# A change to a kernel

A Trainium2 kernel in Tile. Each change is traced through the code before it is run; then its result is given, and at the end why.

## The inputs

From the reference program:

~~~python
D_MODEL = 1024
BATCH = 1
SEQ = 256
DEPTH = 2
GRID_W = 64
CTX_LEN = 256
D_MIX = 1024
HEAD_DIM = 64
EPS = 1e-6
A_GROUPS = 4
A_WIDTH = A_GROUPS * HEAD_DIM
CHUNK = 128
B_HEADS = 8
B_KV_HEADS = 2
B_GROUP = B_HEADS // B_KV_HEADS
B_WIDTH = B_HEADS * HEAD_DIM
B_KV_WIDTH = B_KV_HEADS * HEAD_DIM
Q_BLOCK = 128
ATTN_SCALE = HEAD_DIM ** -0.5
ROPE_THETA = 10000.0
HALF_ROT = HEAD_DIM // 2
ROPE_FREQS = HALF_ROT // 2
C_HEADS = 4
C_WIDTH = C_HEADS * HEAD_DIM
M_CHUNK = 128
F_BIAS_LO = 3.0
F_BIAS_HI = 6.0
SPLIT_SIZES = (A_WIDTH, A_WIDTH, A_WIDTH,
               B_WIDTH, B_KV_WIDTH, B_KV_WIDTH, B_WIDTH,
               C_WIDTH, C_WIDTH, C_WIDTH, C_WIDTH, C_WIDTH, 4 * C_HEADS)
D_IN = 3 * A_WIDTH + 2 * B_WIDTH + 2 * B_KV_WIDTH + 5 * C_WIDTH + 4 * C_HEADS
N_MIXERS = 4
N_HEADS = D_MODEL // HEAD_DIM
RMS_EPS = 1e-6
NEG_INF = -1e30
ATTN_QBLOCK = 128
MOBA_BLOCK = 256
MOBA_TOPK = 3
MOBA_QCHUNK = 32
MLA_HEADS = N_HEADS
MLA_Q_LORA = 3 * D_MODEL // 8
def setup_inputs(seed=0):
    out = dict(first_inputs(seed))
    for name, value in second_inputs(seed + 1).items():
        if name != "x":
            out[name + "_2"] = value
    return out
def setup_inputs(seed=0):
    import zlib
    import numpy as np
    out = dict(_drawn_inputs(seed))
    spreads = {}
    factors = {'b_ada': 4.994,
     'g_norm': 6.622,
     'b_s': 8.0,
     'g_q': 8.0,
     'g_k': 8.0,
     'g_head': 8.0,
     'norm_mix_2': 5.507,
     'norm_final_2': 2.846,
     'b_q_norm_2': 8.0,
     'b_kv_norm_2': 8.0,
     'ffn_conv_b_2': 3.706}
    for name, (base, spread) in spreads.items():
        noise = np.random.default_rng([zlib.crc32(name.encode()), seed]).standard_normal(out[name].shape)
        drawn = base * np.exp(spread * noise) if base else spread * noise
        out[name] = jnp.asarray(drawn.astype(out[name].dtype))
    for name, factor in factors.items():
        out[name] = (out[name] * factor).astype(out[name].dtype)
    return out
~~~

## The kernel

This version passes the check below. Parts that the changes do not touch are left out, as marked.

~~~python
import math
from contextlib import ExitStack
import numpy as np
import concourse.bass as bass
import concourse.tile as tile
from concourse import mybir
from concourse._compat import with_exitstack
F32 = mybir.dt.float32
F32R = mybir.dt.float32r
AF = mybir.ActivationFunctionType
OP = mybir.AluOpType
AX = mybir.AxisListType
D = 1024
KT = 8
DFF = 2816
NF = 22
EPS = 1e-6
NEG = -1e30
SZ = [256, 256, 256, 512, 128, 128, 512, 256, 256, 256, 256, 256, 16]
OFF = np.concatenate([[0], np.cumsum(SZ)]).astype(int)
(AU, AV, AZ, BQ, BK, BV, BZ, CQ, CK, CV, CO, CZ, CG) = [int(o) for o in OFF[:-1]]
def _cols(*spans):
    return np.concatenate([np.arange(a, a + n) for a, n in spans])
GATE_ORDER = np.array([0, 1, 2, 3, 8, 9, 10, 11, 4, 5, 6, 7, 12, 13, 14, 15])
T_CHUNKS = [
# ... lines 26 to 30 left out
ADA_TILES = np.concatenate([[8 + 2 * q, 9 + 2 * q, 2 * q, 2 * q + 1] for q in range(4)] + [range(16, 24)])
FP_COLS = _cols((CO, 128), (CZ, 128), (CO + 128, 128), (CZ + 128, 128),
                (AU, 128), (AZ, 128), (AU + 128, 128), (AZ + 128, 128), (BZ, 512))
PLAN = {
# ... lines 35 to 44 left out
POOL_LO = {}
FWD = [2, 3, 0, 1]
BWD = [3, 2, 1, 0]
@with_exitstack
def tile_two_blocks(ctx: ExitStack, tc: tile.TileContext, A, out, dbg=None):
    nc = tc.nc
    V, S, G, PE = nc.vector, nc.scalar, nc.gpsimd, nc.tensor
    dbg = dbg or {}
    def tap(name, ap):
        if name in dbg:
            nc.sync.dma_start(dbg[name], ap)
    wpool = ctx.enter_context(tc.tile_pool(name="w", bufs=1))
    psum = ctx.enter_context(tc.tile_pool(name="psum", bufs=2, space=bass.MemoryType.PSUM))
    def bank(tag):
        return psum.tile([128, 512], F32, name=tag)
    base = ctx.enter_context(tc.tile_pool(name="base", bufs=1))
    first = ExitStack()
    consts = base
    def const(name):
        ap = A[name]
        t = consts.tile(list(ap.shape), F32, name="c_" + name)
        nc.sync.dma_start(t, ap)
        return t
    consts1 = first.enter_context(tc.tile_pool(name="consts1", bufs=1, side="right", reuse_waits="tile"))
    last_mm, last_tr, last_load = [None], [None], [None]
    def after(ins):
        return tc.issue_after(ins) if ins else ExitStack()
    def mm(o, lhsT, rhs, start=True, stop=True):
        last_mm[0] = PE.matmul(o, lhsT, rhs, start=start, stop=stop).ins
    last_row = {}
    def row(products, kind=None):
        for i, p in enumerate(products):
            with after(last_mm[0] if i else last_row.get(kind)):
                mm(*p)
        last_row[kind] = last_mm[0] if kind else None
    def load(t, src):
        last_load[0] = nc.sync.dma_start(t, src).ins
    def mm3(o, terms):
        n = len(terms)
        for i, (sh, sl, mh, ml) in enumerate(terms):
            mm(o, sh, mh, i == 0, False)
            mm(o, sl, mh, False, False)
            mm(o, sh, ml, False, i == n - 1)
    def stream(pieces, ncol, tiles, sh, sl, tags):
        ps = {t: bank(tag) for t, tag in zip(tiles, tags)}
        for i, w in enumerate(pieces):
            for t in tiles:
                stream_on(ps[t], i, w, ncol, t, sh, sl)
        return ps
    def stream_on(ps, i, piece, ncol, t, sh, sl):
        hi, lo = piece
        ts = slice(t * 128, t * 128 + 128)
        for j in range(2):
            k = 2 * i + j
            c = slice(j * ncol, (j + 1) * ncol)
            mm(ps[:, :ncol], sh[:, k, ts], hi[:, c], k == 0, False)
            mm(ps[:, :ncol], sl[:, k, ts], hi[:, c], False, False)
            mm(ps[:, :ncol], sh[:, k, ts], lo[:, c], False, k == KT - 1)
    def split(hi, lo, src, lo_eng=None):
        S.copy(hi, src)
        (lo_eng or V).tensor_tensor(lo, src, hi.bitcast(F32), op=OP.subtract)
    def w_load(src):
        st = wpool.tile([128, src.shape[-1]], F32, name="st", bufs=4)
        load(st, src)
        return st
    def w_split(st, on_pool):
        hi = wpool.tile(list(st.shape), F32R, name="wh", bufs=5)
        lo = wpool.tile(list(st.shape), F32R, name="wl", bufs=5)
        split(hi, lo, st, G if on_pool else V)
        return hi, lo
    def fetch(src, pieces, key=None):
        r, a = [], 0
        for i, p in enumerate(pieces):
            r.append(w_split(w_load(src[:, a:a + p]), str(i) in POOL_LO.get(key, "")))
            a += p
        assert a == src.shape[-1]
        return r
    x0 = consts1.tile([128, KT, 512], F32, name="xres")
# ... lines 123 to 125 left out
    def transpose(o, i):
        last_tr[0] = PE.transpose(o, i, ident[:i.shape[0], :i.shape[0]]).ins
    def col_bcast(o, col):
        transpose(o, col.to_broadcast([128, 128]))
    ones = consts.tile([128, 128], F32, name="ones")
    G.memset(ones, 1.0)
    nhalf = consts.tile([128, 16], F32, name="nhalf")
    G.memset(nhalf, -0.5)
    msk0 = consts.tile([128, 2, 128], F32, name="c_masks")
    consts = consts1
    def rsqrt_into(dst, ss, mean_scale, eps, tmp):
        n = dst.shape[-1]
        V.tensor_scalar(tmp, ss, mean_scale, eps, op0=OP.mult, op1=OP.add)
        G.tensor_tensor(dst, tmp, nhalf[:, :n], op=OP.pow)
    def xtile():
        return consts.tile([128, KT, 512], F32, name="xres")
    mods = {}
    def ada_mm(ps, i, st):
        h, i = divmod(i, 2)
        for u in range(4):
            r = slice(u * 32, u * 32 + 32)
            w = st[u // 2][:, u % 2 * 256:u % 2 * 256 + 256] if type(st) is list else st[:, u * 256:(u + 1) * 256]
            mm(ps[r, h * 256:(h + 1) * 256], s32[:, 4 * i + u, :], w, i == 0, i == 1)
    def ada_rows(l, j, ps):
        mod, gm = mods[l]
        rows = consts.tile([128, 512], F32, name="adarows", bufs=1)
        S.copy(rows, ps)
        pt = bank("tr")
        for i in range(4):
            transpose(pt[:, i * 128:(i + 1) * 128], rows[:, i * 128:(i + 1) * 128])
        jj = slice(j * 4, j * 4 + 4)
        V.reduce_sum(mod[:, jj, :], pt.rearrange("p (i u r) -> p i r u", u=4, r=32)[:, :, 0:2, :], axis=AX.X)
        V.tensor_tensor(mod[:, jj, :], mod[:, jj, :], bada[:, l, jj].unsqueeze(2).to_broadcast([128, 4, 2]), op=OP.add)
        if j < 4:
            gs = slice(j * 2, j * 2 + 2)
            V.scalar_tensor_tensor(gm[:, gs, :], mod[:, j * 4:j * 4 + 2, :], 1.0,
                                   gnorm[:, l, gs].unsqueeze(2).to_broadcast([128, 2, 2]), op0=OP.add, op1=OP.mult)
    def ada_src(l, j, i):
        return A["w_ada"][j - 4 if l == 0 else 2 + j, :, i * 1024:(i + 1) * 1024]
    def ada(l, j):
        ps = bank("acc")
        for i in range(4):
            ada_mm(ps, i, w_load(ada_src(l, j, i)))
        ada_rows(l, j, ps)
# ... lines 170 to 172 left out
    bada1 = consts.tile([128, 8], F32, name="bada1")
    G.tensor_scalar(bada1.rearrange("p (a b) -> p a b", b=2),
                    bada[:, 0, 0:16].rearrange("p (a b) -> p a b", b=4)[:, :, 0:2], 1.0, None, op0=OP.add)
    for l in range(2):
        mods[l] = (consts.tile([128, 24, 2], F32, name=f"mod{l}"), consts.tile([128, 8, 2], F32, name=f"gm{l}"))
    s32 = consts.tile([128, 8, 32], F32, name="s32")
    G.memset(s32, 0.0)
    with tc.tile_pool(name="ada", bufs=1, side="right", reuse_waits="tile") as sb:
        th = sb.tile([128, 8, 2], F32, name="sil_t")
        S.activation(th, c2, AF.Tanh, scale=0.5)
        V.scalar_tensor_tensor(th, th, 1.0, c2, op0=OP.add, op1=OP.mult)
        V.tensor_scalar(s32[:, :, 0:2], th, 0.5, None, op0=OP.mult)
    idle = bank("sc")
    for _ in range(34):
        mm(idle[:, 0:128], ones, ones)
    late = {}
    gsec = base.tile([128, 6, 8], F32, name="c_g_sec")
    def late_consts():
        nc.sync.dma_start(gsec, A["g_sec"])
        late["tri"] = const("tri")
        late["ropeq"] = const("rope_lat")
        late["bg"] = const("b_gates")
        late["gh"] = const("g_head")
        late["ends"] = const("ends")
        nc.sync.dma_start(msk0, A["masks"])
        mskp = consts.tile([128, 2, 128], F32, name="mskp")
        G.tensor_scalar(mskp[:, 0], msk0[:, 1], -1.0, None, op0=OP.mult)
        G.tensor_scalar(mskp[:, 1], msk0[:, 0], -1.0, None, op0=OP.mult)
        late["mskp"] = mskp
    class Squares:
        def __init__(self, n, sb, acc, sq, eps=EPS):
            self.n, self.sb, self.acc, self.sq, self.k, self.eps = n, sb, acc(), sq, 0, eps
            self.nt = n // 128
        def small(self, name):
            return self.sb.tile([128, self.nt], F32, name=name, bufs=2)
        def columns(self, acc, u):
            for t in range(self.nt):
                c = 2 * (u * self.nt + t)
                mm(self.ps[:, c:c + 2], acc[:, t * 128:(t + 1) * 128], ones[:, 0:2])
            return self.ps[:, 2 * u * self.nt:2 * (u + 1) * self.nt].rearrange("p (t u) -> p t u", u=2)[:, :, 0]
        def add(self, ap, scale=1.0):
# ... lines 214 to 227 left out
        def mean(self, dst):
            V.scalar_tensor_tensor(dst, self.columns(self.last, 1), 1.0 / D, self.head, op0=OP.mult, op1=OP.add)
        def rstd(self, name):
            rc, m = self.small(name), self.small("sqm")
            self.m = m
            self.mean(m)
            G.tensor_tensor(rc, m, nhalf[:, :self.nt], op=OP.pow)
            return rc
    def inv_rows(rr, cols):
        n = cols.shape[-1]
        rr = rr[:, :n * 64].rearrange("p (a b) -> p a b", b=64)
        V.reciprocal(cols, cols)
        V.tensor_copy(rr, cols.unsqueeze(2).to_broadcast([128, n, 64]))
        pt = bank("tr")
        for p in range(n // 2):
            transpose(pt[:, p * 128:(p + 1) * 128], rr[:, 2 * p:2 * p + 2, :].rearrange("p a b -> p (a b)"))
        return pt[:, :n * 64]
    def bcast4(rc):
        pb = bank("tr")
        for t in range(4):
            col_bcast(pb[:, t * 128:(t + 1) * 128], rc[:, t:t + 1])
        return pb
    mod_rows = {}
    def first_layer(l, ncx, x, rc):
# ... lines 252 to 255 left out
        sb = es.enter_context(tc.tile_pool(name=f"L{l}", bufs=1, side="right", reuse_waits="tile"))
        T2 = lambda: sb.tile([128, 512], F32, name="t2", bufs=5)
        TG = lambda: sb.tile([128, ntok], F32, name="tg", bufs=3)
# ... lines 259 to 261 left out
        xnh = xy.tile([128, KT, 512], F32R, name="xyh")
        xnl = xy.tile([128, KT, 512], F32R, name="xyl")
        def normed(k, t1, r):
            xf, t = T2(), T2()
            for hs in (((1,), (0,)) if l and k == 0 else ((0, 1),)):
                s = slice(hs[0] * 256, hs[-1] * 256 + 256)
                V.tensor_tensor(t[:, s], t1[:, s], r[:, s], op=OP.mult)
                for i in hs:
                    c = slice(i * 256, i * 256 + 256)
                    a = S.activation(xf[:, c], t[:, c], AF.Identity, scale=gm[:, k, i:i + 1],
                                     bias=mod[:, k + k // 2 * 2 + 2, i:i + 1]).ins
                V.tensor_copy(xnh[:, k, s], xf[:, s])
                V.tensor_tensor(xnl[:, k, s], xf[:, s], xnh[:, k, s].bitcast(F32), op=OP.subtract)
            return a
        gqk = sb.tile([128, 2, 2, 64], F32, name="c_g_qk")
        bsr = sb.tile([128, 2, 128], F32, name="c_b_s")
        ws = sb.tile([128, 4, 128], F32, name="c_w_s")
        def layer_consts():
            for t, n in ((gqk, "g_qk"), (bsr, "b_s"), (ws, "w_s")):
                nc.sync.dma_start(t, A[n][:, l])
        def fetch_t(ci):
            n = 2 * len(T_CHUNKS[ci])
            return fetch(A[f"w_in_t{ci}"][l], [n] * 4, f"t{l}{ci}")
        if l == 0:
            def ada_tiles(q):
                if q < 2:
                    return [wpool.tile([128, 1024], F32R, name=n, bufs=5).bitcast(F32) for n in ("wh", "wl") * 2]
                if q == 2:
                    return [sb.tile([128, 1024], F32R, name=n).bitcast(F32) for n in ("kh", "kl")] + \
                        [sb.tile([128, 1024], F32, name=n) for n in ("kx", "hsum")]
                t = sb.tile([128, 2, 1024], F32, name="qkT")
                return [t[:, 0], t[:, 1], sb.tile([128, 1024], F32R, name="qs", bufs=1).bitcast(F32),
                        sb.tile([128, 1024], F32, name="vn")]
            n1 = len(T_CHUNKS[1])
            wa, w1 = {}, []
            def load_a(k):
                if k % 2 == 0:
                    tiles = ada_tiles(k // 2)
                    wa[k], wa[k + 1] = tiles[:2], tiles[2:]
                for i, t in enumerate(wa[k]):
                    with after(last_load[0]):
                        load(t, A["w_ada0"][k, :, i * 1024:(i + 1) * 1024])
            def load_w(q):
                with after(last_load[0]):
                    w1.append(w_load(A["w_in_t1"][0, :, 2 * q * n1:2 * (q + 1) * n1]))
# ... lines 307 to 319 left out
            def st_d(k):
                ps = acc[k] = bank("acc")
                for i in range(2):
                    ada_mm(ps, i, wa[k][i])
            def st_s():
                acc["r"] = sq0.rstd("rcx")
            def st_b():
                pb = bcast4(acc["r"])
                S.copy(rb, pb)
            def st_l(k):
                rows = consts.tile([128, 512], F32, name="adarows", bufs=1)[:, :256]
# ... lines 331 to 347 left out
            def st_w(q):
                w1[q] = w_split(w1[q], False)
            def st_t(k):
                hi, lo = w1[k // 2]
                c = slice(k % 2 * n1, k % 2 * n1 + n1)
                for i, t in enumerate(order):
                    if k == 0:
                        pss1[t] = bank(("pv", "pv", "sc", "sc")[i])
                    ts = slice(t * 128, t * 128 + 128)
                    mm(pss1[t], xnh[:, k, ts], hi[:, c], k == 0, False)
                    mm(pss1[t], xnh[:, k, ts], lo[:, c], False, False)
                    mm(pss1[t], xnl[:, k, ts], hi[:, c], False, k == KT - 1)
# ... lines 360 to 371 left out
        for i, nm in enumerate("qk"):
            t = sb.tile([128, 2, 2, 64], F32, name="tab" + nm)
# ... lines 374 to 376 left out
        def t_chunk(ci, w, tiles):
            return stream(w, len(T_CHUNKS[ci]), tiles, xnh, xnl, ["acc", "acc", "sc", "sc"])
        def t_pairs(ci, w, tiles):
            for i in range(0, len(tiles), 2):
                pss = stream(w, len(T_CHUNKS[ci]), tiles[i:i + 2], xnh, xnl, ["acc", "acc"])
                for t in tiles[i:i + 2]:
                    yield t, pss[t]
        kx = sb.tile([128, 4, 256], F32, name="kx")
        gts = sb.tile([128, 4, 16], F32, name="gts")
        va = sb.tile([128, 4, 4, 65], F32, name="va")
        G.memset(va[:, :, :, 64:65], 1.0)
        vb = sb.tile([128, 4, 2, 64], F32, name="vb")
        kh = sb.tile([128, 2, 512], F32R, name="kh")
        kl = sb.tile([128, 2, 512], F32R, name="kl")
        qkT = sb.tile([128, 4, 4, 128], F32, name="qkT")
        vn = sb.tile([128, ntile, 256], F32, name="vn")
        QT = {}
        rq = sb.tile([128, 4, 8], F32, name="rq")
        def rope(dst, src, tab, nh, t, e1=V, e2=V):
            a = T2()[:, :nh * 64].rearrange("p (h d) -> p h d", d=64)
            b = T2()[:, :nh * 64].rearrange("p (h u w d) -> p h u w d", u=2, w=2, d=16)
            e1.tensor_tensor(a, src, tab[:, t, 0, :].unsqueeze(1).to_broadcast([128, nh, 64]), op=OP.mult)
            s5 = src.rearrange("p h (u w d) -> p h u w d", u=2, w=2)
            t4 = tab[:, t, 1, :].rearrange("p (u w d) -> p u w d", u=2, w=2)
            for w in range(2):
                for u in range(2):
                    e1.tensor_tensor(b[:, :, u, w, :], s5[:, :, u, 1 - w, :],
                                     t4[:, u, w, :].unsqueeze(1).to_broadcast([128, nh, 16]), op=OP.mult)
            e2.tensor_tensor(dst, a, b.rearrange("p h u w d -> p h (u w d)"), op=OP.add)
        pss = pss1 if l == 0 else t_chunk(1, fetch_t(1), order)
        for t in order:
# ... lines 408 to 413 left out
            ss = sb.tile([128, 2], F32, name="ssk", bufs=2)
            V.reduce_sum(ss, sq[:, :128].rearrange("p (h d) -> p h d", d=64), axis=AX.X)
            tm = sb.tile([128, 2], F32, name="tmk", bufs=2)
            rk = sb.tile([128, 2], F32, name="rk", bufs=2)
# ... lines 418 to 420 left out
            k2 = sb.tile([128, 2, 2, 64], F32, name="k2", bufs=2)
# ... lines 422 to 432 left out
        for t in oorder:
# ... lines 434 to 437 left out
            ss = sb.tile([128, 8], F32, name="ssq", bufs=2)
            V.reduce_sum(ss, sq.rearrange("p (h d) -> p h d", d=64), axis=AX.X)
            tm = sb.tile([128, 8], F32, name="tmq", bufs=2)
# ... lines 441 to 452 left out
            QT[t] = sb.tile([128, 512], F32, name="qo", bufs=ntile)
            S.copy(QT[t], pt)
        def chunk_k():
            for t, ps in t_pairs(0, fetch_t(0), order):
                S.activation(kx[:, t, :], ps[:, 0:256], AF.Copy, scale=0.125)
                V.tensor_tensor(gts[:, t, :], ps[:, 256:272], bg[:, l, :], op=OP.add)
                pt = bank("tr")
                for p in range(2):
                    transpose(pt[:, p * 128:(p + 1) * 128], kx[:, t, p * 128:(p + 1) * 128])
                S.copy(qkT[:, t, 2:4, :], pt[:, 0:256].rearrange("p (a b) -> p a b", b=128))
        b = sb.tile([128, 2, 4, 4], F32, name="bcum")
        R = sb.tile([128, 2, 4, 4], F32, name="R")
        Mc = sb.tile([128, 2, 4, 4], F32, name="Mc")
        ex = sb.tile([128, 4, 2, 4, 4], F32, name="ex")
        def gate_stats():
            li = sb.tile([128, 4, 8], F32, name="li")
            V.tensor_copy(li, gts[:, :, 0:8])
            f = gts[:, :, 8:16]
            nf = sb.tile([128, 4, 8], F32, name="nf")
            V.scalar_tensor_tensor(nf, f, -1.0, f, op0=OP.mult, op1=OP.min)
            ef = sb.tile([128, 4, 8], F32, name="ef")
            S.activation(ef, nf, AF.Exp)
            S.activation(ef, ef, AF.Ln, bias=1.0)
            lf = sb.tile([128, 4, 8], F32, name="lf")
# ... lines 477 to 483 left out
            bend = sb.tile([128, 4, 8], F32, name="bend")
# ... lines 485 to 488 left out
            for d in range(2):
# ... lines 490 to 495 left out
                Mr = sb.tile([4, 512], F32, name=f"Mr{d}")
                be = sb.tile([4, 8], F32, name=f"be{d}")
                V.tensor_copy(be, pe_[0:4, 0:8])
                mrow = sb.tile([4, 8], F32, name=f"mrow{d}")
# ... lines 500 to 516 left out
            Me = sb.tile([128, 2, 4, 4], F32, name="Me")
            V.tensor_copy(Me, pe2[:, 0:32].rearrange("p (d c h) -> p d c h", d=2, h=4))
            mp = sb.tile([128, 2, 4, 4], F32, name="mp")
# ... lines 520 to 529 left out
        def chunk_q():
            for t, ps in t_pairs(2, fetch_t(2), oorder):
# ... lines 532 to 542 left out
                mu = sb.tile([128, 4], F32, name="mu", bufs=2)
# ... lines 544 to 547 left out
                va_ = sb.tile([128, 4], F32, name="va_", bufs=2)
                V.reduce_sum(va_, u[:, 256:512].rearrange("p (h d) -> p h d", d=64), axis=AX.X)
                tm = sb.tile([128, 4], F32, name="tmv", bufs=2)
                rs = sb.tile([128, 4], F32, name="rsv", bufs=2)
# ... lines 552 to 555 left out
        def f_block(w):
            ps = bank("acc")
            hi, lo = w
            mm3(ps[:, :ntok], [(hi[:, k * 128:(k + 1) * 128], lo[:, k * 128:(k + 1) * 128],
                                xnh[:, k, :ntok], xnl[:, k, :ntok]) for k in range(KT)])
            return ps[:, :ntok]
        def silu2(dst, ps):
            th = TG()[:, :ntok]
            S.activation(th, ps, AF.Tanh, scale=0.5)
            V.scalar_tensor_tensor(dst, th, 1.0, ps, op0=OP.add, op1=OP.mult)
        gh4 = sb.tile([128, 2], F32, name="gh4")
        G.tensor_scalar(gh4, gh[:, l, :], 0.25, None, op0=OP.mult)
        hsum = sb.tile([128, ntile, 256], F32, name="hsum")
        Cst = [[sb.tile([128, 130], F32, name=f"C{d}{p}") for p in range(2)] for d in range(2)]
# ... lines 570 to 574 left out
        def scores(c):
            ps = [bank("sc"), bank("sc")]
            row([(ps[q][:, p * 128:(p + 1) * 128], qkT[q * 64:q * 64 + 64, c, 2 + p, :], qkT[q * 64:q * 64 + 64, c, p, :])
                 for p in range(2) for q in (1, 0)], "scores")
            return ps
        HP = [0, 2, 1, 3]
        def rstep(i, d):
            c = (FWD if d == 0 else BWD)[i]
            emit = ncx or c < 2
            if emit:
# ... lines 585 to 590 left out
                for h in range(4):
                    s = slice(h * 128, (h + 1) * 128)
                    S.activation(ag[:, s], ag[:, s], AF.Exp, scale=-1.0, bias=R[:, d, c, HP[h]:HP[h] + 1])
                sps = scores(c)
                for q in range(2):
                    s = slice(q * 256, q * 256 + 256)
                    V.tensor_tensor(ag[:, s], ag[:, s], sps[q][:, :256], op=OP.mult)
                pa = bank("pv")
                for h in range(4):
                    mm(pa[:, h * 65:(h + 1) * 65], ag[:, HP[h] * 128:(HP[h] + 1) * 128], va[:, c, h, :])
                a3 = pa[:, :260].rearrange("p (h d) -> p h d", d=65)
                n3 = sb.tile([128, 4, 65], F32, name="n3", bufs=2)
                if i:
                    pb_ = bank("pv")
                    for p in range(2):
                        mm(pb_[:, p * 130:(p + 1) * 130], qkT[:, c, p, :], Cst[d][p])
                    V.tensor_tensor(n3, pb_[:, :260].rearrange("p (h d) -> p h d", d=65),
                                    ex[:, 0, d, c, :].unsqueeze(2).to_broadcast([128, 4, 65]), op=OP.mult)
# ... lines 609 to 611 left out
                den = sb.tile([128, 4], F32, name="den", bufs=2)
                V.scalar_tensor_tensor(den, n3[:, :, 64], -1.0, n3[:, :, 64], op0=OP.mult, op1=OP.max)
                V.tensor_tensor(den, den, ex[:, 3, d, c, :], op=OP.max)
                V.reciprocal(den, den)
                h3 = hsum[:, c, :].rearrange("p (h d) -> p h d", d=64)
                db = den.unsqueeze(2).to_broadcast([128, 4, 64])
                if c not in done:
                    V.tensor_tensor(h3, n3[:, :, 0:64], db, op=OP.mult)
                    done[c] = 1
# ... lines 621 to 624 left out
            if i < 3:
                wv = sb.tile([128, 4, 65], F32, name="wv", bufs=2)
                G.tensor_tensor(wv, va[:, c], ex[:, 2, d, c, :].unsqueeze(2).to_broadcast([128, 4, 65]), op=OP.mult)
                pu = bank("pv")
                row([(pu[h % 2 * 64:h % 2 * 64 + 64, h // 2 * 65:h // 2 * 65 + 65], kx[:, c, h * 64:(h + 1) * 64], wv[:, h, :])
                     for h in range(4)])
                for h in range(4):
                    p, q = h // 2, h % 2
                    r = slice(q * 64, q * 64 + 64)
                    u = pu[r, p * 65:p * 65 + 65]
                    cs = Cst[d][p][r, q * 65:q * 65 + 65]
# ... lines 636 to 640 left out
        def head_norm(c):
            h3 = hsum[:, c, :].rearrange("p (h d) -> p h d", d=64)
            sq = T2()[:, :256]
            S.activation(sq, hsum[:, c, :], AF.Square)
            ss = sb.tile([128, 4], F32, name="ssh", bufs=2)
            V.reduce_sum(ss, sq.rearrange("p (h d) -> p h d", d=64), axis=AX.X)
            tm = sb.tile([128, 4], F32, name="tmh", bufs=2)
            rs = sb.tile([128, 4], F32, name="rsh", bufs=2)
            rsqrt_into(rs, ss, 1.0 / 64, EPS, tm)
            V.tensor_tensor(h3, h3, rs.unsqueeze(2).to_broadcast([128, 4, 64]), op=OP.mult)
        def y_c(c):
            pt = bank("tr")
            for p in range(2):
                transpose(pt[:, p * 128:(p + 1) * 128], hsum[:, c, p * 128:(p + 1) * 128])
            for p in range(2):
                gg = gate[:, 6 + p, c * 128:(c + 1) * 128]
                V.scalar_tensor_tensor(gg, pt[:, p * 128:(p + 1) * 128], gh4[:, p:p + 1], gg, op0=OP.mult, op1=OP.mult)
        obs, att = {}, {}
        def attend(t, i):
            keys = slice(0, 512) if t < 2 else slice(256, 512)
            ktl = [0, 1, 2, 3] if t < 2 else [2, 3]
            nk = 128 * len(ktl)
            j, p = divmod(i, 2)
            if i == 0:
                qs = sb.tile([128, 2, 512], F32R, name="qs", bufs=1 if ncx else 2)
                for u in range(2):
                    own, oth = slice(u * 64, u * 64 + 64), slice(64 - u * 64, 128 - u * 64)
                    S.copy(qs[own, u, :], QT[t][own, :])
                    V.tensor_tensor(qs[oth, u, :], QT[t][own, :], qs[own, u, :].bitcast(F32), op=OP.subtract)
                obs[t] = sb.tile([128, 512], F32, name="qo", bufs=ntile)
                att[t] = qs, sb.tile([128, 8], F32, name="dn", bufs=2), {}
            qs, dn, po = att[t]
            if p == 0:
                po[j] = bank("pv")
            PT = []
            for u in range(2):
                h = 2 * i + u
                c = slice(i * 128, (i + 1) * 128)
                ps = bank("sc")
                mm(ps[:, :nk], qs[:, u, c], kh[:, j, keys], True, False)
                mm(ps[:, :nk], qs[:, u, c], kl[:, j, keys], False, True)
                nb = sb.tile([128, 1], F32, name="nb", bufs=4)
                V.reduce_max(nb, ps[:, :nk], axis=AX.X, negate=True)
                P = sb.tile([128, 512], F32, name="P", bufs=2)
                S.activation(P[:, :nk], ps[:, :nk], AF.Exp, bias=nb, accum_out=dn[:, h:h + 1])
                pt = bank("tr")
                for k in range(len(ktl)):
                    transpose(pt[:, k * 128:(k + 1) * 128], P[:, k * 128:(k + 1) * 128])
                PT.append(sb.tile([128, 512], F32, name="PT", bufs=3))
                S.copy(PT[u][:, :nk], pt[:, :nk])
            row([(po[j][u * 64:u * 64 + 64, p * 128:(p + 1) * 128], vb[:, kt, j, :], PT[u][:, k * 128:(k + 1) * 128],
                  k == 0, k == len(ktl) - 1) for k, kt in enumerate(ktl) for u in (1, 0)])
            if p:
                oj = obs[t][:, j * 256:(j + 1) * 256]
                S.copy(oj, inv_rows(T2(), dn[:, j * 4:j * 4 + 4]))
                V.tensor_tensor(oj, po[j][:, :256], oj, op=OP.mult)
        def y_b(t):
            gg = gate[:, 2:6, t * 128:(t + 1) * 128]
            V.scalar_tensor_tensor(gg, obs[t].rearrange("p (a b) -> p a b", b=128), 0.5, gg, op0=OP.mult, op1=OP.mult)
# ... lines 700 to 719 left out
        def g_mlp(p):
            ps = bank("sc")
            row([(ps[q * 64:q * 64 + 64, c * 128:(c + 1) * 128], vn[:, c, (2 * p + q) * 64:(2 * p + q + 1) * 64],
                  ws[:, 2 * p + q, :]) for c in range(ntile) for q in range(2)])
            sv = TG()[:, :ntok]
            V.tensor_tensor(sv.rearrange("p (c t) -> p c t", t=128), ps[:, :ntok].rearrange("p (c t) -> p c t", t=128),
                            bsr[:, p, :].unsqueeze(1).to_broadcast([128, ntile, 128]), op=OP.add)
            V.scalar_tensor_tensor(gate[:, p, :], sv, 0.25, gate[:, p, :], op0=OP.mult, op1=OP.mult)
        y, korder, wo = [], [], []
        def y_split(k):
            if not y:
                wo.append(fetch(A["w_out"][l, 0], [1024, 1024], f"w{l}0"))
                y.extend(xy.tile([128, KT, 512], F32R, name=n) for n in ("xyh", "xyl"))
            split(y[0][:, k, :ntok], y[1][:, k, :ntok], gate[:, k, :])
            korder.append(k)
        steps = {"a": attend, "k": chunk_k, "s": gate_stats, "q": chunk_q, "r": rstep, "g": gates, "d": ada,
                 "n": head_norm, "m": g_mlp, "c": y_c, "b": y_b, "y": y_split}
# ... lines 737 to 739 left out
        wo = wo[0]
        xo = xtile() if ncx else x
        if ncx:
            sqs = Squares(ntok, consts, TG, TG)
        else:
            gsq = consts.tile([128, 8, 2], F32, name="gsq")
            G.memset(gsq[:, :, 0], 1.0)
            G.tensor_tensor(gsq[:, :, 1], gsec[:, 0], gsec[:, 0], op=OP.mult)
            epst = consts.tile([128, 2], F32, name="epst")
            G.memset(epst[:, 0:1], EPS)
            G.memset(epst[:, 1:2], 0.0)
            psq = [bank("pv") for _ in range(2)]
            g01 = consts.tile([128, 8], F32, name="g01")
            G.tensor_tensor(g01, gsec[:, 0], gsec[:, 1], op=OP.mult)
            hh, hl = yh[:, :, 256:512], yl[:, :, 256:512]
        if ncx:
            gt = {4: ada_tiles(2), 5: ada_tiles(3), 3: []}
            for n, m in (("qo", ntile), ("PT", 3), ("P", 1)):
                gt[3] += [sb.tile([128, 512], F32, name=n, bufs=m if n != "P" else 2) for _ in range(m)]
            for j in (4, 5):
                for i in range(4):
                    load(gt[j][i], ada_src(1, j, i))
            for k in range(8):
                load(gt[3][k], A["w_ada"][5, :, k * 512:(k + 1) * 512])
            gt[3] = [gt[3][2 * i:2 * i + 2] for i in range(4)]
        for i in range(4):
            w = wo
            wo = fetch(A["w_out"][l, i + 1], [1024, 1024], f"w{l}{i + 1}") if i < 3 else None
            for q in range(2):
# ... lines 769 to 771 left out
                mm3(ps[:, :ntok], [(hi[:, k * 128:(k + 1) * 128], lo[:, k * 128:(k + 1) * 128],
                                    yh[:, k, :ntok], yl[:, k, :ntok]) for k in korder])
                if ncx:
                    xr = TG()
                    nc.sync.dma_start(xr, A["xc"][:, fb, :])
# ... lines 777 to 794 left out
            def left_mm(j):
                pa[j] = bank(("acc", "acc", "sc")[j - 3])
                for i in range(4):
                    ada_mm(pa[j], i, gt[j][i])
# ... lines 799 to 811 left out
        q = consts.tile([128, 2, 2], F32, name="rq2")
# ... lines 813 to 815 left out
        rr = consts.tile([128, 2, 2], F32, name="rr2c")
# ... lines 817 to 819 left out
    negs = consts.tile([4, 128], F32, name="negs")
    V.memset(negs, NEG)
    def gelu2(dst, ps, tmp):
        S.activation(tmp, ps, AF.Square, scale=math.sqrt(0.044715 * math.sqrt(2 / math.pi)))
        V.scalar_tensor_tensor(tmp, tmp, math.sqrt(2 / math.pi), ps, op0=OP.add, op1=OP.mult)
        S.activation(tmp, tmp, AF.Tanh)
        V.scalar_tensor_tensor(dst, tmp, 1.0, ps, op0=OP.add, op1=OP.mult)
    xy = first.enter_context(tc.tile_pool(name="xy", bufs=1, side="right", reuse_waits="tile"))
    x, rc = first_layer(0, True, x0, None)
    tap("x1", x)
    rc0, hh1, hl1, rc = first_layer(1, False, x, rc)
    tap("x2", x)
    consts = ctx.enter_context(tc.tile_pool(name="consts2", bufs=1, reuse_waits="tile"))
# ... lines 833 to 836 left out
    h = consts.tile([128, KT, 256], F32, name="hres")
    cmask = consts.tile([128, 256], F32, name="cmask")
# ... lines 839 to 841 left out
    class Norm:
        def __init__(self, gi):
            self.gi = gi
            self.sq = Squares(256, hp, lambda: hp.tile([128, 256], F32, name="nacc"),
                              lambda: hp.tile([128, 256], F32, name="nsq", bufs=2))
            if gi < 5:
                self.hh = hp.tile([128, KT, 256], F32R, name="hh", bufs=1)
                self.hl = hp.tile([128, KT, 256], F32R, name="hl", bufs=1)
            else:
                self.hg = hp.tile([128, KT, 256], F32, name="hg", bufs=1)
        def add(self, k):
            if self.gi < 5:
                g = gsec[:, self.gi, k:k + 1]
                S.activation(self.hh[:, k, :], h[:, k, :], AF.Copy, scale=g)
                V.scalar_tensor_tensor(self.hl[:, k, :], h[:, k, :], g, self.hh[:, k, :].bitcast(F32),
                                       op0=OP.mult, op1=OP.subtract)
            self.sq.add(h[:, k, :])
            if self.gi == 5:
                S.activation(self.hg[:, k, :], h[:, k, :], AF.Copy, scale=gsec[:, 5, k:k + 1])
        def rstd(self):
            return self.sq.rstd("nrc")
    def rows_of(sb, rc, name="nrb"):
        pb = bank("tr")
        for t in range(2):
            col_bcast(pb[:, t * 128:(t + 1) * 128], rc[:, t:t + 1])
        rb = sb.tile([128, 256], F32, name=name, bufs=1)
        S.copy(rb, pb[:, :256])
        return rb
    def scores_of(qT, kT, *heads):
        ps = [bank("sc") for _ in heads]
        hp_ = list(zip(heads, ps))
        row([(p[:, 0:128], qT(hd, 0), kT(hd, 0, 128)) for hd, p in hp_[::-1]] +
            [(p[:, 128:384], qT(hd, 1), kT(hd, 0, 256)) for hd, p in hp_[::-1]], "heads")
        return dict(hp_)
    def weights_of(sb, ps, hd, dn, scale, bufs):
        d0 = hd // 2 * 4 + hd % 2
        sm = sb.tile([128, 384], F32, name="sm", bufs=2)
        nb = sb.tile([128, 2], F32, name="nb2", bufs=3)
        V.tensor_tensor_reduce(out=sm[:, 0:128], in0=ps[:, 0:128], in1=cmask[:, 128:256], op0=OP.add,
                               op1=OP.min, scale=-scale, scalar=3e38, accum_out=nb[:, 0:1])
        V.tensor_tensor_reduce(out=sm[:, 128:384], in0=ps[:, 128:384], in1=cmask, op0=OP.add,
                               op1=OP.min, scale=-scale, scalar=3e38, accum_out=nb[:, 1:2])
        S.activation(sm[:, 0:128], sm[:, 0:128], AF.Exp, scale=-1.0, bias=nb[:, 0:1], accum_out=dn[:, d0:d0 + 1])
        S.activation(sm[:, 128:384], sm[:, 128:384], AF.Exp, scale=-1.0, bias=nb[:, 1:2], accum_out=dn[:, d0 + 2:d0 + 3])
        pt = bank("tr")
        for i in range(3):
            transpose(pt[:, i * 128:(i + 1) * 128], sm[:, i * 128:(i + 1) * 128])
        PT = sb.tile([128, 384], F32, name="PT2", bufs=bufs)
        if hd % 2:
            V.tensor_copy(PT, pt[:, :384])
        else:
            S.copy(PT, pt[:, :384])
        return PT
    def values_of(PTs, va, g0):
        po = bank("pv")
        come = [hd for hd in PTs if g0 <= hd < g0 + 4]
        for p in sorted(range(2), key=lambda p: max(come.index(g0 + 2 * p + u) for u in range(2))):
            us = sorted(range(2), key=lambda u: -come.index(g0 + 2 * p + u))
            row([(po[u * 64:u * 64 + 64, p * 256 + t * 128:p * 256 + (t + 1) * 128], va[:, kt, g0 + 2 * p + u, :],
                  PTs[g0 + 2 * p + u][:, i * 128:(i + 1) * 128], kt == 0, kt == t)
                 for t, kt, i in ((0, 0, 0), (1, 0, 1), (1, 1, 2)) for u in us])
        return po
    def out_heads(sb, po, dn, oh, ol, g):
        pt = inv_rows(sb.tile([128, 512], F32, name="rr2", bufs=1), dn[:, 8 * g:8 * g + 8])
        o = sb.tile([128, 2, 256], F32, name="ov", bufs=2)
        of = o.rearrange("p a b -> p (a b)")
        S.copy(of, pt)
        V.tensor_tensor(of, po, of, op=OP.mult)
        split(oh[:, 2 * g:2 * g + 2, :], ol[:, 2 * g:2 * g + 2, :], o)
    def w_o_proj(name, src, oh, ol, first, nrm):
        w = first
        for i in range(4):
            nxt = fetch(src[i + 1], [1024, 1024], f"{name}{i + 1}") if i < 3 else None
# ... lines 915 to 923 left out
    def moba(hh, hl, rc):
        es = ExitStack()
        sb = es.enter_context(tc.tile_pool(name="moba", bufs=1, reuse_waits="tile"))
        tab = sb.tile([128, 2, 2, 64], F32, name="mtab")
        for t in range(2):
            V.tensor_scalar(tab[:, t], rope2[:, t], rc[:, t:t + 1], None, op0=OP.mult)
        va = sb.tile([128, 2, 16, 64], F32, name="mva")
        dn = sb.tile([128, 32], F32, name="mdn")
        QT = sb.tile([128, 8, 256], F32, name="mQT")
        KTt = sb.tile([128, 8, 256], F32, name="mKT")
        def fetch_q(i):
            return fetch(A["a_w_qkv"][i], [1024] * 4, f"q{i}")
        qT = lambda hd, t: QT[(hd % 2) * 64:(hd % 2) * 64 + 64, hd // 2, t * 128:(t + 1) * 128]
        kT = lambda hd, a, b_: KTt[(hd % 2) * 64:(hd % 2) * 64 + 64, hd // 2, a:b_]
        def project(i, w):
            kind, half = ((0, 0), (1, 0), (0, 1), (1, 1), (2, 0), (2, 1))[i]
            pss = stream(w, 512, [0, 1], hh, hl, ["sc", "sc"] if i == 1 else ["acc", "acc"])
            for t in range(2):
                ps = pss[t]
                p3 = ps.rearrange("p (h d) -> p h d", d=64)
                if kind == 2:
                    S.activation(va[:, t, half * 8:half * 8 + 8, :], p3, AF.Copy, scale=rc[:, t:t + 1])
                    continue
                a = sb.tile([128, 8, 64], F32, name="ra", bufs=2)
                b = sb.tile([128, 8, 64], F32, name="rb", bufs=2)
# ... lines 949 to 958 left out
                S.copy(dst[:, half * 4:half * 4 + 4, t * 128:(t + 1) * 128], pt.rearrange("p (a b) -> p a b", b=128))
        PTs, ov, sc = {}, {}, {}
        w = {i: fetch_q(i) for i in range(2)}
        def proj(i):
            project(i, w.pop(i))
            w[i + 2] = fetch_q(i + 2) if i < 4 else fetch(A["a_w_o"][0], [1024, 1024], "m0") if i == 4 else None
        def residual():
            rb0 = rows_of(sb, rc0)
            for k in range(KT):
                V.scalar_tensor_tensor(h[:, k, :], x[:, k, 0:256], gsec[:, 0, k:k + 1], rb0, op0=OP.mult, op1=OP.mult)
            tap("h0", h)
        def weights(hd):
            pair = hd & ~1
            if pair not in sc:
                sc.update(scores_of(qT, kT, pair, pair + 1))
            PTs[hd] = weights_of(sb, sc[hd], hd, dn, 0.125, 16)
        def values(g):
            ov[g] = values_of(PTs, va, 4 * g)
        steps = {"p": proj, "x": residual, "h": weights, "v": values}
        plan, late_ = PLAN["moba"].split("|")
        for f_ in plan.split():
            steps[f_[0]](*([int(f_[1:])] if f_[1:] else []))
        first.close()
        nonlocal hp
        hp = ctx.enter_context(tc.tile_pool(name="hp", bufs=2, side="right", reuse_waits="tile"))
        sb2 = es.enter_context(tc.tile_pool(name="moba2", bufs=1, side="right", reuse_waits="tile"))
        oh = sb2.tile([128, 8, 256], F32R, name="moh")
        ol = sb2.tile([128, 8, 256], F32R, name="mol")
# ... lines 987 to 994 left out
    def mla(nrm):
        es = ExitStack()
        sb = es.enter_context(tc.tile_pool(name="mla", bufs=1, reuse_waits="tile"))
# ... lines 998 to 1001 left out
        cqT = [sb.tile([128, 3, 256], F32R, name=n) for n in ("cqh", "cql")]
        ckT = [sb.tile([128, 2, 256], F32R, name=n) for n in ("ckh", "ckl")]
        krT = sb.tile([32, 256], F32, name="krT")
        rq = sb.tile([128, 2], F32, name="lrq")
        rkv = sb.tile([128, 2], F32, name="lrkv")
        em = sb.tile([128, 2], F32, name="lr2")
        V.tensor_scalar(em, nrm.sq.m, EPS, None, op0=OP.mult)
        def lora_rstd(ps, n, t, dst):
            sq = sb.tile([128, 384], F32, name="lsq", bufs=1)
            ss = sb.tile([128, 2], F32, name="lss", bufs=2)
            S.activation(sq[:, :n], ps[:, :n], AF.Square, accum_out=ss[:, 0:1])
            rsqrt_into(dst, ss[:, 0:1], 1.0 / n, em[:, t:t + 1], ss[:, 1:2])
# ... lines 1014 to 1016 left out
        for t in range(2):
            ps = pss[t]
            lora_rstd(ps, 256, t, rkv[:, t:t + 1])
            cc = sb.tile([128, 384], F32, name="lcc", bufs=2)
            S.copy(cc[:, 0:256], ps[:, 0:256])
            k1 = sb.tile([128, 32], F32, name="lk1", bufs=2)
            k2 = sb.tile([128, 32], F32, name="lk2", bufs=2)
# ... lines 1024 to 1037 left out
        for t in range(2):
            ts = slice(t * 128, t * 128 + 128)
            ck = sb.tile([128, 2, 128], F32, name="lck", bufs=2)
# ... lines 1041 to 1045 left out
        for t in range(2):
            ps = pss[t]
            lora_rstd(ps, 384, t, rq[:, t:t + 1])
            cc = sb.tile([128, 384], F32, name="lcc", bufs=2)
# ... lines 1050 to 1058 left out
        K96 = sb.tile([96, 16, 256], F32, name="K96")
# ... lines 1060 to 1064 left out
        def keys_of(i):
            hi, lo = wk[i // 4]
            c0 = (i % 4) * 256
            ps = bank(("acc", "pv")[kn[0] % 2])
            kn[0] += 1
            mm3(ps[:, :256], [(hi[:, c0 + k * 128:c0 + (k + 1) * 128], lo[:, c0 + k * 128:c0 + (k + 1) * 128],
                               ckT[0][:, k, :], ckT[1][:, k, :]) for k in range(2)])
            S.copy(K96[0:64, 2 * i, :], ps[0:64, :256])
            V.tensor_copy(K96[0:64, 2 * i + 1, :], ps[64:128, :256])
        tab = sb.tile([128, 2, 2, 32], F32, name="ltab")
        for t in range(2):
            V.tensor_scalar(tab[:, t], rope3[:, t], rq[:, t:t + 1], None, op0=OP.mult)
        Q96 = sb.tile([96, 16, 256], F32, name="Q96")
        oh = sb.tile([128, 8, 256], F32R, name="loh")
        ol = sb.tile([128, 8, 256], F32R, name="lol")
        qT = lambda hd, t: Q96[:, hd, t * 128:(t + 1) * 128]
        kT = lambda hd, a, b_: K96[:, hd, a:b_]
        va = sb.tile([128, 2, 16, 64], F32, name="lva")
        dn = sb.tile([128, 32], F32, name="ldn")
        def values(i, w):
            hi, lo = w
            for t in range(2):
                ts = slice(t * 128, t * 128 + 128)
                ps = bank("acc")
                mm3(ps, [(ckT[0][:, k, ts], ckT[1][:, k, ts], hi[:, k * 512:(k + 1) * 512], lo[:, k * 512:(k + 1) * 512])
                         for k in range(2)])
                S.copy(va[:, t, i * 8:i * 8 + 8, :], ps.rearrange("p (h d) -> p h d", d=64))
        def queries(i):
            for t in range(2):
# ... lines 1094 to 1097 left out
                qc = sb.tile([128, 4, 96], F32, name="qc", bufs=2)
                S.activation(qc[:, :, 0:64], p3[:, :, 0:64], AF.Copy, scale=rq[:, t:t + 1])
                q2 = sb.tile([128, 4, 32], F32, name="q2", bufs=2)
# ... lines 1101 to 1109 left out
        PTs, ov = {}, {}
        wv, wo = [], []
        def queries_w(i):
            queries(i)
            if i < 2:
                wq.append(fetch(A["b_w_uq"][i + 2], [384] * 3, f"u{i + 2}"))
            elif i == 2:
                wv.extend(fetch(A["b_w_uv"], [1024, 1024], "v"))
            else:
                wo.append(fetch(A["b_w_o"][0], [1024, 1024], "n0"))
        def weights(hd):
            PTs[hd] = weights_of(sb, scores_of(qT, kT, hd)[hd], hd, dn, scale, 12)
        def value_heads(g):
            ov[g] = values_of(PTs, va, 4 * g)
# ... lines 1124 to 1132 left out
    def ffn(l, nrm):
        es = ExitStack()
        sb = es.enter_context(tc.tile_pool(name=f"ffn{l}", bufs=1, reuse_waits="tile"))
# ... lines 1136 to 1138 left out
        ah = sb.tile([128, NF, 256], F32R, name="ah")
        al = sb.tile([128, NF, 256], F32R, name="al")
        def fetch_d(fb):
            a = A["w_dn"][l, fb]
            return fetch(a[:, :2048], [1024, 1024]) + fetch(a[:, 2048:], [768])
        for f in range(NF):
# ... lines 1145 to 1153 left out
            gn = sb.tile([128, 258], F32, name="gn", bufs=3)
# ... lines 1155 to 1157 left out
            t0 = sb.tile([128, 256], F32, name="t0", bufs=3)
# ... lines 1159 to 1162 left out
            ur = sb.tile([128, 256], F32, name="ur", bufs=3)
# ... lines 1164 to 1193 left out
    rb = hp.tile([128, 256], F32, name="nacc")
# ... lines 1195 to 1199 left out
def _fp(a):
    return a.reshape(-1, 128, a.shape[-1]).transpose(1, 0, 2)
def _kpack(w):
    k, n = w.shape
    return w.reshape(k // 128, 128, n).transpose(1, 0, 2).reshape(128, -1)
def _blocks(w, bw=128):
    n = w.shape[1]
    return np.stack([_kpack(w[:, i:i + bw]) for i in range(0, n, bw)])
def _pairs(b):
    return b.reshape(b.shape[0] // 2, 2, 128, -1).transpose(0, 2, 1, 3).reshape(b.shape[0] // 2, 128, -1)
# ... lines 1210 to 1224 left out
    def tab(cos, sin):
        t = np.stack([cos, sin], 1).astype(f)
        return t.reshape(2, 128, 2, -1).transpose(1, 0, 2, 3)
# ... lines 1228 to 1278 left out
def kernel(**inputs):
# ... lines 1280 to 1283 left out
    aps = {n: nc.dram_tensor(n, a.shape, mybir.dt.from_np(a.dtype), kind="ExternalInput").ap()
           for n, a in arrays.items()}
    out = nc.dram_tensor("out_0_dram", (128, 8, 256), F32, kind="ExternalOutput").ap()
# ... lines 1287 to 1292 left out
~~~

## The check

Each version is built for the chip and then run in the instruction-level simulator with its race detector on. The run must end, and the outputs must be finite and agree with the reference within bounds. A version can fail by a data race, a semaphore race, a deadlock, NaN or inf, wrong values, a read of memory that it has not written, or a refusal by the build. The simulator fills memory that was never written with NaN and refuses most reads of bytes that still belong to an earlier tile. Tile gives a tile its slot at its first write; tiles of one tag take their slots in the order in which the code first writes them, while other ready work may be reordered; a deadlock over slots is found when the kernel is built. The race detector takes semaphore waits and drains, with what follows from them, as order. Queue order serves between TensorE's matmuls and transposes, except in the row-tile case below; on another engine it does not order a compute instruction's write after an earlier compute instruction's read, whatever the distance. It also counts as data races, when nothing orders them, two engines on one PSUM bank and 32-partition quadrant, reads included; two matmuls from different row tiles of one tiling mode into one bank and quadrant; and two Pool instructions in which different Q7 cores both read or both write the same 16 partitions, the cores being counted from each operand's start partition. A wait on an engine's compute instruction covers its earlier compute instructions. Most reads of SBUF or PSUM bytes last written under another tensor's name are refused, padding included.

## Change 1, to the kernel above

~~~diff
--- before.py
+++ after.py
@@ -141,11 +141,14 @@
         return consts.tile([128, KT, 512], F32, name="xres")
     mods = {}
     def ada_mm(ps, i, st):
+        row(ada_products(ps, i, st, i % 2 == 0))
+    def ada_products(ps, i, st, first):
         h, i = divmod(i, 2)
+        r = []
         for u in range(4):
-            r = slice(u * 32, u * 32 + 32)
             w = st[u // 2][:, u % 2 * 256:u % 2 * 256 + 256] if type(st) is list else st[:, u * 256:(u + 1) * 256]
-            mm(ps[r, h * 256:(h + 1) * 256], s32[:, 4 * i + u, :], w, i == 0, i == 1)
+            r.append((ps[u * 32:u * 32 + 32, h * 256:(h + 1) * 256], s32[:, 4 * i + u, :], w, first, not first))
+        return r
     def ada_rows(l, j, ps):
         mod, gm = mods[l]
         rows = consts.tile([128, 512], F32, name="adarows", bufs=1)
@@ -164,8 +167,9 @@
         return A["w_ada"][j - 4 if l == 0 else 2 + j, :, i * 1024:(i + 1) * 1024]
     def ada(l, j):
         ps = bank("acc")
-        for i in range(4):
-            ada_mm(ps, i, w_load(ada_src(l, j, i)))
+        for i in (0, 2):
+            a, b = [w_load(ada_src(l, j, i + u)) for u in range(2)]
+            row(ada_products(ps, i + 1, b, True) + ada_products(ps, i, a, False))
         ada_rows(l, j, ps)
     c2 = const("cvec")
     bada = const("b_ada")
@@ -669,9 +673,7 @@
                     V.tensor_tensor(qs[oth, u, :], QT[t][own, :], qs[own, u, :].bitcast(F32), op=OP.subtract)
                 obs[t] = sb.tile([128, 512], F32, name="qo", bufs=ntile)
                 att[t] = qs, sb.tile([128, 8], F32, name="dn", bufs=2), {}
-            qs, dn, po = att[t]
-            if p == 0:
-                po[j] = bank("pv")
+            qs, dn, PTs = att[t]
             PT = []
             for u in range(2):
                 h = 2 * i + u
@@ -686,14 +688,20 @@
                 pt = bank("tr")
                 for k in range(len(ktl)):
                     transpose(pt[:, k * 128:(k + 1) * 128], P[:, k * 128:(k + 1) * 128])
-                PT.append(sb.tile([128, 512], F32, name="PT", bufs=3))
+                PT.append(sb.tile([128, 512], F32, name="PT", bufs=3 if ncx else 4))
                 S.copy(PT[u][:, :nk], pt[:, :nk])
-            row([(po[j][u * 64:u * 64 + 64, p * 128:(p + 1) * 128], vb[:, kt, j, :], PT[u][:, k * 128:(k + 1) * 128],
-                  k == 0, k == len(ktl) - 1) for k, kt in enumerate(ktl) for u in (1, 0)])
+            PTs[p] = PT
+            if p == 0:
+                PTs["o"] = bank("pv") if ncx else None
+            if p or ncx:
+                po = PTs["o"] = PTs["o"] or bank("pv")
+                row([(po[u * 64:u * 64 + 64, q * 128:(q + 1) * 128], vb[:, kt, j, :], PTs[q][u][:, k * 128:(k + 1) * 128],
+                      k == 0, k == len(ktl) - 1)
+                     for q in ((p,) if ncx else (1, 0)) for k, kt in enumerate(ktl) for u in (1, 0)])
             if p:
                 oj = obs[t][:, j * 256:(j + 1) * 256]
                 S.copy(oj, inv_rows(T2(), dn[:, j * 4:j * 4 + 4]))
-                V.tensor_tensor(oj, po[j][:, :256], oj, op=OP.mult)
+                V.tensor_tensor(oj, po[:, :256], oj, op=OP.mult)
         def y_b(t):
             gg = gate[:, 2:6, t * 128:(t + 1) * 128]
             V.scalar_tensor_tensor(gg, obs[t].rearrange("p (a b) -> p a b", b=128), 0.5, gg, op0=OP.mult, op1=OP.mult)
@@ -895,11 +903,11 @@
     def values_of(PTs, va, g0):
         po = bank("pv")
         come = [hd for hd in PTs if g0 <= hd < g0 + 4]
-        for p in sorted(range(2), key=lambda p: max(come.index(g0 + 2 * p + u) for u in range(2))):
-            us = sorted(range(2), key=lambda u: -come.index(g0 + 2 * p + u))
-            row([(po[u * 64:u * 64 + 64, p * 256 + t * 128:p * 256 + (t + 1) * 128], va[:, kt, g0 + 2 * p + u, :],
-                  PTs[g0 + 2 * p + u][:, i * 128:(i + 1) * 128], kt == 0, kt == t)
-                 for t, kt, i in ((0, 0, 0), (1, 0, 1), (1, 1, 2)) for u in us])
+        us = {p: sorted(range(2), key=lambda u: -come.index(g0 + 2 * p + u)) for p in range(2)}
+        row([(po[u * 64:u * 64 + 64, p * 256 + t * 128:p * 256 + (t + 1) * 128], va[:, kt, g0 + 2 * p + u, :],
+              PTs[g0 + 2 * p + u][:, i * 128:(i + 1) * 128], kt == 0, kt == t)
+             for p in sorted(us, key=lambda p: -come.index(g0 + 2 * p + us[p][0]))
+             for t, kt, i in ((0, 0, 0), (1, 0, 1), (1, 1, 2)) for u in us[p]])
         return po
     def out_heads(sb, po, dn, oh, ol, g):
         pt = inv_rows(sb.tile([128, 512], F32, name="rr2", bufs=1), dn[:, 8 * g:8 * g + 8])
~~~

### Trace

1. The hunks, in order.
   - `ada_mm` now calls `row(ada_products(...))`. The outputs are still `ps[u*32:u*32+32, h*256:(h+1)*256]`, with `s32` and `w` as operands.
   - `ada` takes two `st` tiles per trip and issues the second tile's products before the first's, in one "acc" bank.
   - `attend` replaces the `po` dict with `PTs`, holding keys 0, 1 and "o". Tag "PT" gets 4 slots when `ncx` is false.
   - In `attend` without `ncx`, the "pv" bank and its matmuls move to p = 1, in the order q = 1, 0. With `ncx` they stay per p.
   - `values_of` merges two rows into one and reverses the pair order (tags "PT2", "pv").

2. Indices and flags in `ada_mm`. It passes `i % 2 == 0` with the undivided i. The callee's `divmod(i, 2)` gives (0,0), (0,1), (1,0), (1,1) for i = 0..3, so `first` is True, False, True, False, which equals the removed `i == 0`. `not first` equals `i == 1`. Each tuple has five entries and `mm(*p)` takes five. `gt[3][i]` remains a list of two [128,512] tiles, so `u % 2 * 256` stays within 512. Nothing changes except the order edges.

3. Flags in `ada`. For i = 0: b is source block 1, so h = 0, inner index 1, `s32[:, 4..7]`, start True. Then a is block 0, inner 0, `s32[:, 0..3]`, start False and stop True. For i = 2: blocks 3 and 2 go to columns 256:512. Does a False-start matmul meet a clear bit? The Trainium skill's PSUM page says that a matmul with `first_mm` clears bits over the whole bank in the quadrants written. Block 3 at u = 0 therefore clears quadrant 0, columns 0:256 included, but that group must already be finished. The two `row` calls have no `issue_after` edge between them (i = 0 with kind None gives `after(None)`). Could block 3 be reordered ahead of block 0, which would then overwrite? Both are matmuls into one tile and bank. `row` itself adds no edge between the two calls, so program order has to come from elsewhere.

4. Following that question: the earlier code had the same shape without any `issue_after` edge, with block 2's start coming after block 1's accumulate in code. The loads are issued in code order on one queue, blocks 0, 1, 2, 3, and priority follows code order. Even if reordered between load completions, block 3 arrives last. Once blocks 1 and 0 are both in, the first row's eight matmuls are ready together. The ordering is no looser than before. No new inversion follows.

5. Slots of "st" (bufs=4). Block b's matmul is first and a's matmul has an edge behind it, so both tiles must be resident at once. With three `st` tiles stuck elsewhere, a would hold the fourth and b would wait for a's release for ever. Who can be stuck? An `st` tile of `fetch` waits only for its `w_split`, which needs a "wh"/"wl" slot (5 each). In `chunk_k` and `chunk_q`, four pieces are fetched and consumed inside the same step; `y_split` fetches two. Pieces already consumed in code release their slots without needing `ada`, unless those readers stand behind `ada`'s "acc" bank, and code order puts them ahead. Prefetching in `gates` is left out and is not guessed at. From the printed lines two slots come free.

6. `attend` with `ncx`. At p = 0, `PTs["o"] = bank("pv")` and the row runs q in (0,), columns 0:128. At p = 1, `PTs["o"] or bank("pv")` keeps the bank, a tile object rather than None, and q = 1 writes columns 128:256. The product reads `PTs[q][u]`, stored as `PTs[p] = PT` just above. At i = 2, p is 0 again and a fresh bank replaces the old one, after oj of j = 0 was formed at i = 1. The key is now per t instead of per (t, j). A plan running i = 2 before i = 1 for one t would mix them; PLAN is left out, and the i order 0, 1, 2, 3 is the natural one.

7. `attend` without `ncx` (t = 0, 1). At i = 0: "o" is None, two PT tiles are written, no matmul. At i = 1: two more, making four live with bufs=4, then `bank("pv")` and eight products for q = 1 (k = 0..3, u = 1, 0), then eight for q = 0. At i = 2 the first PT needs a slot back, whose reader is in the row already emitted. With bufs=3 the fourth copy would have blocked; the 4 closes that. Could a10 come between a00 and a01? Then four tiles would be held with no row to free them. Under the old code that interleaving would have parked both "pv" banks (bufs=2) while `rstep` also needs "pv", so such a plan is unlikely, though not printed.

8. PSUM flags for that row. q = 1, k = 0 starts, clearing quadrants of the u half; its chain runs to k = 3 before q = 0 starts, by the `row` edges. The q = 0 start clears only bits, and q = 1's data is complete. The u halves use partitions 0:64 and 64:128, different quadrants. All operands have K = 128, so one row tile; queue order serves. Then `po[:, :256]` is read by VectorE after all sixteen products, a dependency Tile tracks. `oj` reads `dn[:, j*4:j*4+4]`, written as h = 4j+2p+u by both p steps.

9. Space: one extra [128,512] float32 PT adds 2 KiB per partition, only in layer 1. There "qo" has 2 slots against 4 (4 KiB less), "tg" saves 3 KiB, and `hsum` and `vn` save 4 KiB together, against 4 KiB more for `qs`. Layer 0's pool is the larger, on the printed lines. The `gt[3]` list takes "PT" three times and only under `ncx`, matching bufs=3.

10. `values_of`. For g0 = 0 arriving 0, 1, 2, 3: us = {0:[1,0], 1:[3-2=1,0]}; keys -1 and -3, so p = 1 goes first, then p = 0. Each reads PTs already written, since `come.index` would raise otherwise. Per p: (t0,kt0) start and stop; (t1,kt0) start; (t1,kt1) stop. The start at (t1,kt0) clears bits after t0 is done; p = 0's starts come after p = 1's last product, now forced by the single row. Columns p*256+t*128 span 0:512, all written.

11. Slots of "PT2": 16 in `moba`, so all heads fit. In `mla` there are 12. Early pairs are now released only once the group's last head exists. A hang would need a group straddling a thirteenth outstanding head; groups are four heads and `value_heads(g)` follows its own, with the plan left out. In code order every release precedes what it did before.

12. Weighing: no certain fault emerges. The riskiest new demand is four live PT tiles in layer 1, closed by `bufs=3 if ncx else 4`; next is the paired `st` tiles, closed by `bufs=4`. The remaining doubt is a slot deadlock through unprinted plans. The forecast is a pass.

Verdict before the run: it passes the check (chance of passing: 82 in 100).

### Result

The version passed the check.

## Why change 1 passed

A near version was refused by the build:

~~~text
AssertionError: In a pool, same tags must have the same bufs, align_bytes and offset, but bufs 3 != 5 or align_bytes 32 != 32 or offset None != None for PT
  line 1292, in kernel: tile_two_blocks(tc, aps, out)
  line 832, in tile_two_blocks: x, rc = first_layer(0, True, x0, None)
  line 762, in first_layer: gt[3] += [sb.tile([128, 512], F32, name=n, bufs=m if n != "P" else 2) for _ in range(m)]
~~~

From that version to this one:

~~~diff
--- before.py
+++ after.py
@@ -689,11 +689,15 @@
                 for k in range(len(ktl)):
                     transpose(pt[:, k * 128:(k + 1) * 128], P[:, k * 128:(k + 1) * 128])
-                PT.append(sb.tile([128, 512], F32, name="PT", bufs=5))
+                PT.append(sb.tile([128, 512], F32, name="PT", bufs=3 if ncx else 4))
                 S.copy(PT[u][:, :nk], pt[:, :nk])
             PTs[p] = PT
+            if p == 0:
+                PTs["o"] = bank("pv") if ncx else None
+            if p or ncx:
+                po = PTs["o"] = PTs["o"] or bank("pv")
+                row([(po[u * 64:u * 64 + 64, q * 128:(q + 1) * 128], vb[:, kt, j, :], PTs[q][u][:, k * 128:(k + 1) * 128],
+                      k == 0, k == len(ktl) - 1)
+                     for q in ((p,) if ncx else (1, 0)) for k, kt in enumerate(ktl) for u in (1, 0)])
             if p:
-                po = bank("pv")
-                row([(po[u * 64:u * 64 + 64, q * 128:(q + 1) * 128], vb[:, kt, j, :], PTs[q][u][:, k * 128:(k + 1) * 128],
-                      k == 0, k == len(ktl) - 1) for q in (1, 0) for k, kt in enumerate(ktl) for u in (1, 0)])
                 oj = obs[t][:, j * 256:(j + 1) * 256]
                 S.copy(oj, inv_rows(T2(), dn[:, j * 4:j * 4 + 4]))
~~~

The place where this could most easily have broken is the slot count of tag "PT". Without `ncx`, the products of both pairs are issued in one row at p = 1, so four PT tiles are live at once. `bufs=3 if ncx else 4` gives exactly four.

With `ncx` the pool of `first_layer(0, True, ...)` has a second allocator of the same tag: `for n, m in (("qo", ntile), ("PT", 3), ("P", 1))`, which calls `sb.tile(..., name=n, bufs=m ...)`. The rule comes from the message: in a pool, the same tag must have the same bufs. The near version wrote `bufs=5` in `attend` for both layers, and the build stopped at that `gt[3] +=` line with `bufs 3 != 5 ... for PT`. The passing line gives 3 under `ncx`, and that block runs only under `ncx`, so layer 1 is free to use 4.

With "PT" held at 3 in layer 0, this version runs the row per p there. `for q in ((p,) if ncx else (1, 0))` does so: the row that reads a pair's two tiles comes before the next pair in the code, so their slots can come free. The differing lines restore that as well. Whether 3 slots with the deferred row would deadlock is not run.

On a chip. No chip run of this version is shown, and a pass in the simulator leaves that open.

The trace in hindsight. The forecast was right. Steps 7 and 9 decided it: four live tiles against four slots, and "matching bufs=3" under `ncx`.

Step 10 holds: for arrivals 0, 1, 2, 3 the keys are -1 for p = 0 and -3 for p = 1, so p = 1 goes first. Only `3-2=1` is muddled, and its [1,0] is right.

Step 3 leaves "program order has to come from elsewhere" open; step 4 closes it by guessed load order. Its "block 3 arrives last" is unsupported: the Trainium skill's DMA page says that completion is not FIFO per issuing engine.

Steps 5, 6, 7 and 11 rest on the unprinted PLAN or left-out lines. The pass settles their slot doubts for this build and simulator.

To carry over. When a change alters the buffer count of a pool tag, find every other `tile` call with that tag in the same pool, and check that the counts agree under each branch as well as covering the live tiles.
